# A change to a kernel

A Trainium2 kernel in Tile for eight cores. Each change is traced through the code before it is run; then its result is given, and at the end why.

## The inputs

From the reference program:

~~~python
D_MODEL = 2048
BATCH = 1
SEQ = 256
DEPTH = 2
N_MIXERS = 4
DEEPNORM_ALPHA = (2.0 * DEPTH) ** 0.25
DEEPNORM_BETA = (8.0 * DEPTH) ** -0.25
LN_EPS = 1e-5
D_FF = 4 * D_MODEL
NEG_INF = -1e30
LRU_WIDTH = D_MODEL
LRU_BLOCKS = 8
LRU_BLOCK_W = LRU_WIDTH // LRU_BLOCKS
CONV_WIDTH = 4
LRU_C = 8.0
ATTN_HEAD_DIM = 128
ATTN_HEADS = D_MODEL // ATTN_HEAD_DIM
MOBA_BLOCK = 256
MOBA_TOPK = 3
MOBA_Q_CHUNK = 16
ROPE_THETA = 500000.0
ROPE_DIM = ATTN_HEAD_DIM // 4
RWKV_HEAD_DIM = 64
RWKV_HEADS = D_MODEL // RWKV_HEAD_DIM
RWKV_DECAY_LORA = 96
RWKV_AAA_LORA = 96
RWKV_GATE_LORA = 256
RWKV_LNX_EPS = 64e-5
POOL_WINDOWS = (2, 4, 8, 16)
POOL_GROUPS = len(POOL_WINDOWS)
POOL_GROUP_W = D_MODEL // POOL_GROUPS
kernel_name = "hybrid_rglru_moba_rwkv7_pool_deepnorm"
~~~

The reference program's inputs, by name, type and shape, before any split over the cores:

~~~text
x: bfloat16 [1, 256, 2048]
ln_g: bfloat16 [2, 2, 2048]
ln_b: bfloat16 [2, 2, 2048]
mlp_w1: bfloat16 [2, 2048, 8192]
mlp_w2: bfloat16 [2, 8192, 2048]
rg_w_in: bfloat16 [1, 2048, 4096]
rg_conv_w: bfloat16 [1, 4, 2048]
rg_conv_b: bfloat16 [1, 2048]
rg_gate_a_w: bfloat16 [1, 8, 256, 256]
rg_gate_a_b: bfloat16 [1, 8, 256]
rg_gate_x_w: bfloat16 [1, 8, 256, 256]
rg_gate_x_b: bfloat16 [1, 8, 256]
rg_lambda: bfloat16 [1, 2048]
rg_w_out: bfloat16 [1, 2048, 2048]
moba_w_qkv: bfloat16 [1, 2048, 6144]
moba_w_out: bfloat16 [1, 2048, 2048]
rwkv_mu: bfloat16 [0, 6, 2048]
rwkv_w_rkv: bfloat16 [0, 3, 2048, 2048]
rwkv_w0: bfloat16 [0, 2048]
rwkv_w_w1: bfloat16 [0, 2048, 96]
rwkv_w_w2: bfloat16 [0, 96, 2048]
rwkv_a0: bfloat16 [0, 2048]
rwkv_a_w1: bfloat16 [0, 2048, 96]
rwkv_a_w2: bfloat16 [0, 96, 2048]
rwkv_g_w1: bfloat16 [0, 2048, 256]
rwkv_g_w2: bfloat16 [0, 256, 2048]
rwkv_k_k: bfloat16 [0, 2048]
rwkv_k_a: bfloat16 [0, 2048]
rwkv_r_k: bfloat16 [0, 32, 64]
rwkv_lnx_g: bfloat16 [0, 2048]
rwkv_lnx_b: bfloat16 [0, 2048]
rwkv_w_out: bfloat16 [0, 2048, 2048]
pool_w: bfloat16 [0, 4, 512, 512]
pool_scale: bfloat16 [0, 2048]
~~~

## The kernel

This version passes the check below.

~~~python
import numpy as np
import ml_dtypes
from contextlib import ExitStack
from concourse import mybir, bass
F32 = mybir.dt.float32
BF = mybir.dt.bfloat16
AF = mybir.ActivationFunctionType
OP = mybir.AluOpType
AX = mybir.AxisListType
M8 = ("core_a", "core_b", "hbm")
D = 2048
ALPHA = 4.0 ** 0.25
EPS = 1e-5
GR = [list(range(8))]
T = 256
NX = 30
def input_shard_spec():
    return {
        "x": (None, None, M8),
        "mlp_w1": (None, None, M8),
        "mlp_w2": (None, M8, None),
        "rg_conv_w": (None, None, M8),
        "rg_conv_b": (None, M8),
        "rg_gate_a_w": (None, M8, None, None),
        "rg_gate_a_b": (None, M8, None),
        "rg_gate_x_w": (None, M8, None, None),
        "rg_gate_x_b": (None, M8, None),
        "rg_lambda": (None, M8),
        "rg_w_out": (None, None, M8),
        "moba_w_out": (None, None, M8),
        "ln_g": (None, None, M8),
        "ln_b": (None, None, M8),
    }
def _consts():
    bf = np.zeros((128, 128 + 128 + 32), np.float32)
    bf[:, :128] = np.eye(128)
    i = np.arange(128)
    bf[:, 128:256] = np.where(i[None, :] <= i[:, None], 0.0, -1e30)
    for m in range(32):
        bf[(m + 16) % 32, 256 + m] = 1.0
    pos = np.arange(T, dtype=np.float32)
    inv = (np.float32(500000.0) ** (-np.arange(0, 32, 2, dtype=np.float32) / np.float32(32))).astype(np.float32)
    ang = (pos[:, None] * inv[None, :]).astype(np.float32)
    c, s = np.cos(ang).T, np.sin(ang).T
    f = np.zeros((32, 512), np.float32)
    f[:16, :T] = c
    f[16:, :T] = c
    f[:16, T:] = -s
    f[16:, T:] = s
    return bf.astype(ml_dtypes.bfloat16), f
def kernel(tc, ins, outs):
    nc = tc.nc
    ET = mybir.EngineType
    with tc.manual_schedule(engines={ET.PE, ET.Activation, ET.DVE, ET.Pool, ET.SP}):
        _body(tc, nc, ins, outs)
def _run(gen, hooks):
    for i, _ in enumerate(gen):
        for f in hooks.get(i, ()):
            f()
def _body(tc, nc, ins, outs):
    V, S, G, PE = nc.vector, nc.scalar, nc.gpsimd, nc.tensor
    out = outs[0]
    es = ExitStack()
    cpool = es.enter_context(tc.sbuf_pool(name="cst", bufs=1))
    wpool = es.enter_context(tc.sbuf_pool(name="wts", bufs=8))
    wk = es.enter_context(tc.sbuf_pool(name="wk", bufs=2))
    est = ExitStack()
    erl = est.enter_context(tc.sbuf_pool(name="erl", bufs=1))
    acc = es.enter_context(tc.psum_pool(name="acc", bufs=4))
    tps = es.enter_context(tc.psum_pool(name="tps", bufs=1))
    H = (0, 1)
    def e1(shape, dt, name):
        return erl.tile(shape, dt, name=name)
    def t1(shape, dt, name):
        return cpool.tile(shape, dt, name=name)
    def tpt(shape, dt=BF):
        return tps.tile(shape, dt, name="tp", bufs=2)
    def stt(shape, dt=F32):
        return tps.tile(shape, dt, name="st", bufs=1)
    def acct(shape, dt=F32):
        return acc.tile(shape, dt, name="acc")
    bfc, fc = _consts()
    bfc_d = nc.inline_tensor(bfc, name="bfc")
    fc_d = nc.inline_tensor(fc, name="fc")
    RX = {}
    for l in range(2):
        for h in range(2):
            RX["y", l, h] = t1([128, 8, 2, 128], BF, f"yall{l}{h}")
            RX["yr", l, h] = t1([128, 8, 256], BF, f"yr{l}{h}")
            for s_ in range(2):
                RX["z", l, s_, h] = t1([128, 8, 2, 130], BF, f"zall{l}{s_}{h}")
                RX["st", l, s_, h] = t1([8, 256], F32, f"st8{l}{s_}{h}")
    RX["gb"] = t1([2, 8, 256], BF, "gbrow")
    cc = es.enter_context(tc.collective(replica_groups=GR, shared_outs=[v[:] for v in RX.values()], sems=NX))
    nx = [0]
    def xch(dst, src, pattern, kind, acq=None):
        sem = cc.sems[nx[0]]
        nx[0] += 1
        inc = cc.remote_dma_broadcast_einops(dst, src, remote_sem=sem, **{kind: pattern})
        cc.wait_inc(sem, inc, acquire=[dst if acq is None else acq])
    DEP = mybir.DependencyInfo(mybir.DependencyClass.Sync, mybir.DependencyReason.DATA)
    hist = []
    KD = 3
    def wload(dst, src, after=None):
        i = nc.sync.dma_start(out=dst, in_=src)
        if after is not None:
            tc.add_manual_dep(i.ins, after.ins.name, DEP, reason="pace")
        if len(hist) >= KD:
            tc.add_manual_dep(i.ins, hist[-KD].ins.name, DEP, reason="pace")
        hist.append(i)
    xo_in = e1([128, 2, 256], BF, "xo_in")
    nc.sync.dma_start(out=xo_in[:], in_=ins["x"][0].rearrange("(h p) c -> p h c", p=128))
    cb = t1([128, 288], BF, "cb")
    nc.scalar.dma_start(out=cb[:], in_=bfc_d[:, :])
    ident = cb[:, 0:128]
    maskneg = cb[:, 128:256]
    rot = cb[:, 256:288]
    prm = e1([16, 128], BF, "prm")
    row = 0
    ptab = {}
    def flat(name):
        ap = ins[name]
        return ap[tuple([slice(None)] * len(ap.shape))].flatten()
    for name, n in (("rg_conv_w", 8), ("rg_lambda", 2), ("rg_conv_b", 2), ("rg_gate_a_b", 2), ("rg_gate_x_b", 2)):
        (nc.scalar if n == 8 else G).dma_start(out=prm[row:row + n, :], in_=flat(name).rearrange("(r p) -> r p", p=128))
        ptab[name] = row
        row += n
    S.preload_act_table_set("natural_log_exp_and_others")
    pid = nc.sync.partition_id()
    win = ins["rg_w_in"][0].rearrange("(k p) c -> p k c", p=128)
    wu = wpool.tile([128, 16, 256], BF, name="w")
    def wu_load(j):
        wload(wu[:, 4 * j:4 * j + 4, :], win[:, 4 * j:4 * j + 4, bass.ds(pid * 256 + 2048, 256)])
    wu_load(0)
    wu_load(1)
    jw = t1([128, 512], BF, "jw")
    V.memset(jw[:], 0.0)
    ones = t1([128, 1], BF, "ones")
    V.memset(ones[:], 1.0)
    ones8 = t1([8, 128], F32, "ones8")
    V.memset(ones8[:], 1.0)
    cst = t1([128, 2], F32, "cstc")
    V.memset(cst[:, 0:1], 1e-18)
    V.memset(cst[:, 1:2], float(np.log(0.5)))
    us = e1([128, 2, T + 4], BF, "us")
    V.memset(us[:, :, 0:4], 0.0)
    junk = tps.tile([128, 512], F32, name="junk", bufs=1)
    def warm(n):
        for _ in range(n):
            PE.matmul(junk[:], jw[:, 0:128], jw[:], start=True, stop=True)
    xT = [RX["yr", 1, h] for h in H]
    xTo = [e1([128, 256], BF, f"xTo{h}") for h in H]
    xtp = []
    warm(4)
    for h in H:
        tp = tpt([128, 256])
        for kk in range(2):
            PE.transpose(tp[:, kk * 128:(kk + 1) * 128], xo_in[:, h, kk * 128:(kk + 1) * 128], ident)
        V.tensor_copy(xTo[h][:], tp[:])
        xch(xT[h][:], xTo[h][:], "R p f -> S p R f", "repeat")
        xtp.append(tp)
    xtrig = cc.last_trigger
    xo = t1([128, 2, T], F32, "xo")
    for h in H:
        V.tensor_scalar(xo[:, :, h * 128:(h + 1) * 128], xtp[h][:].rearrange("p (a t) -> p a t", a=2), ALPHA, None, OP.mult)
    prm2 = e1([16, 128], BF, "prm2")
    G.dma_start(out=prm2[0:8, :], in_=flat("ln_g").rearrange("(r p) -> r p", p=128))
    G.dma_start(out=prm2[8:16, :], in_=flat("ln_b").rearrange("(r p) -> r p", p=128))
    gbs = e1([2, 256], BF, "gbs")
    G.dma_start(out=gbs[0:1, :], in_=ins["ln_g"][1, 1:2, :])
    G.dma_start(out=gbs[1:2, :], in_=ins["ln_b"][1, 1:2, :])
    wga = e1([128, 2, 256], BF, "wga")
    wgx = e1([128, 2, 256], BF, "wgx")
    wu_load(2)
    wu_load(3)
    wload(wga[:], ins["rg_gate_a_w"][0, 0].rearrange("(k p) c -> p k c", p=128), after=xtrig)
    wload(wgx[:], ins["rg_gate_x_w"][0, 0].rearrange("(k p) c -> p k c", p=128))
    wg = wpool.tile([128, 16, 256], BF, name="w")
    for j in range(4):
        wload(wg[:, 4 * j:4 * j + 4, :], win[:, 4 * j:4 * j + 4, bass.ds(pid * 256, 256)])
    def load_wo(ap):
        w = wpool.tile([128, 16, 256], BF, name="w")
        r = ap.rearrange("(k p) c -> p k c", p=128)
        for j in range(4):
            wload(w[:, 4 * j:4 * j + 4, :], r[:, 4 * j:4 * j + 4, :])
        return w
    def load_w1(l, chunks=range(4), after=None):
        r = ins["mlp_w1"][l].rearrange("(k p) c -> p k c", p=128)
        ws = []
        for j in chunks:
            w = wpool.tile([128, 16, 256], BF, name="w")
            for i in range(4):
                wload(w[:, 4 * i:4 * i + 4, :], r[:, 4 * i:4 * i + 4, 256 * j:256 * j + 256], after=after)
                after = None
            ws.append(w)
        return ws
    def load_w2(l):
        r = ins["mlp_w2"][l].rearrange("(k p) c -> p k c", p=128)
        ws = []
        for j in range(4):
            w = wpool.tile([128, 8, 512], BF, name="w")
            for i in range(4):
                wload(w[:, 2 * i:2 * i + 2, :], r[:, 2 * i:2 * i + 2, 512 * j:512 * j + 512])
            ws.append(w)
        return ws
    def load_qkv():
        r = ins["moba_w_qkv"][0].rearrange("(k p) c -> p k c", p=128)
        ws = []
        for j in range(3):
            w = wpool.tile([128, 16, 256], BF, name="w")
            for i in range(4):
                wload(w[:, 4 * i:4 * i + 4, :], r[:, 4 * i:4 * i + 4, bass.ds(pid * 256 + 2048 * j, 256)])
            ws.append(w)
        return ws
    wo0 = load_wo(ins["rg_w_out"][0])
    fcs = t1([32, 512], F32, "fcs")
    nc.sync.dma_start(out=fcs[:], in_=fc_d[:, :])
    w1_0 = load_w1(0, range(0, 2))
    pp = stt([128, 16], BF)
    pr_ = e1([128, 16], F32, "pr_")
    lt = e1([128, 12], F32, "lt")
    chalf = e1([128, 2], F32, "chalf")
    diag = e1([128, 8, 128], BF, "diag")
    cw = ptab["rg_conv_w"]
    def rg_params():
        PE.transpose(pp[:], prm[:], ident[0:16, 0:16])
        V.tensor_copy(pr_[:], pp[:])
        lam = pr_[:, ptab["rg_lambda"]:ptab["rg_lambda"] + 2]
        V.tensor_scalar(lt[:, 0:2], lam, -1.0, 0.0, OP.mult, OP.max)
        V.tensor_scalar(lt[:, 2:4], lam, -1.0, None, OP.mult)
        V.tensor_tensor(lt[:, 2:4], lt[:, 2:4], lam, OP.min)
        S.activation(lt[:, 4:6], lt[:, 2:4], AF.Exp)
        S.activation(lt[:, 6:8], lt[:, 4:6], AF.Ln, bias=1.0)
        S.preload_act_table_set("exp_and_others")
        for i in range(8):
            V.tensor_scalar(diag[:, i, :], ident, pr_[:, cw + i:cw + i + 1], None, OP.mult)
        V.tensor_tensor(lt[:, 8:10], lt[:, 0:2], lt[:, 6:8], OP.add)
        V.tensor_scalar(chalf[:], lt[:, 8:10], -4.0, None, OP.mult)
    pp2 = stt([128, 16], BF)
    pc = t1([128, 16], F32, "pc")
    pca = t1([128, 16], F32, "pca")
    pgg = t1([128, 12], F32, "pgg")
    pay = {}
    gxo = t1([128, 2, T], F32, "gxo")
    def ln_params():
        PE.transpose(pp2[:], prm2[:], ident[0:16, 0:16])
        V.tensor_copy(pc[:], pp2[:])
        V.tensor_scalar(pca[:], pc[:], ALPHA, None, OP.mult)
        V.tensor_tensor(pgg[:, 0:6], pca[:, 0:6], pc[:, 2:8], OP.mult)
        V.tensor_tensor(pgg[:, 6:12], pca[:, 8:14], pc[:, 2:8], OP.mult)
        xch(RX["gb"][:], gbs[:], "R p f -> S p R f", "repeat")
        for kk in range(2):
            G.tensor_scalar(gxo[:, kk, :], xo[:, kk, :], pc[:, kk:kk + 1], None, OP.mult)
        for l in range(2):
            for s_ in range(2):
                o = (l * 2 + s_) * 2
                for h in H:
                    p = t1([128, 2, 130], BF, f"pay{l}{s_}{h}")
                    G.tensor_copy(p[:, :, 128:129], pc[:, o:o + 2].unsqueeze(2))
                    G.tensor_copy(p[:, :, 129:130], pc[:, 8 + o:10 + o].unsqueeze(2))
                    pay[l, s_, h] = p
    def et(name, dt=F32):
        return [e1([128, 2, 128], dt, f"{name}{h}") for h in H]
    uc, ub, tt = et("uc"), et("ub", BF), [e1([128, 4, 128], F32, f"tt{h}") for h in H]
    a_, th, a2, bx, hh, sq, gl, la = (et(n) for n in ("a_", "th", "a2", "bx", "hh", "sq", "gl", "la"))
    up, gp = [None, None], [None, None]
    def rowsel(r):
        return ident[0:16, r:r + 1].broadcast_to((16, 128))
    def inproj(dst, w, h):
        P = acct([128, 2, 128])
        dst[h] = P
        for m in range(2):
            for k in range(16):
                PE.matmul(P[:, m, :], w[:, k, m * 128:(m + 1) * 128], xT[h][:, k // 2, (k % 2) * 128:(k % 2 + 1) * 128], start=(k == 0), stop=(k == 15))
                if k % 8 == 7:
                    yield
    def conv(h):
        P = acct([128, 2, 128])
        for m in range(2):
            for j in range(4):
                PE.matmul(P[:, m, :], diag[:, 2 * j + m, :], us[:, m, 1 + j + 128 * h:129 + j + 128 * h], start=(j == 0), stop=False)
            PE.matmul(P[:, m, :], prm[:], rowsel(ptab["rg_conv_b"] + m), start=False, stop=True)
        S.copy(ub[h][:], P[:])
        V.tensor_copy(uc[h][:], P[:])
    def gates(h):
        P = acct([128, 4, 128])
        for g, w in enumerate((wga, wgx)):
            for m in range(2):
                d = P[:, 2 * g + m, :]
                for k in range(2):
                    PE.matmul(d, w[:, k, m * 128:(m + 1) * 128], ub[h][:, k, :], start=(k == 0), stop=False)
                PE.matmul(d, prm[:], rowsel(ptab["rg_gate_a_b"] + 2 * g + m), start=False, stop=True)
        S.activation(tt[h][:], P[:], AF.Tanh, scale=0.5)
        for m in range(2):
            V.tensor_scalar(la[h][:, m, :], tt[h][:, m, :], chalf[:, m:m + 1], chalf[:, m:m + 1], OP.mult, OP.add)
        S.activation(a_[h][:], la[h][:], AF.Exp)
        S.activation(th[h][:], la[h][:], AF.Tanh, scale=-1.0)
        V.scalar_tensor_tensor(bx[h][:], tt[h][:, 2:4, :], 1.0, uc[h][:], OP.add, OP.mult)
    def lru_a(h):
        V.tensor_tensor(a2[h][:], a_[h][:], a_[h][:], OP.mult)
        V.scalar_tensor_tensor(th[h][:], a2[h][:], 1.0, th[h][:], OP.add, OP.mult)
    def lru_b(h):
        S.activation(th[h][:], th[h][:], AF.Ln, bias=cst[:, 0:1])
        S.activation(th[h][:], th[h][:], AF.Exp, scale=0.5, bias=cst[:, 1:2])
        V.tensor_tensor(bx[h][:], bx[h][:], th[h][:], OP.mult)
        for m in range(2):
            init = 0.0 if h == 0 else hh[0][:, m, 127:128]
            V.tensor_tensor_scan(hh[h][:, m, :], a_[h][:, m, :], bx[h][:, m, :], init, OP.mult, OP.add)
    K2 = 0.7978845608028654
    def gelu_a(h):
        S.activation(sq[h][:], gp[h][:], AF.Square)
        V.tensor_scalar(sq[h][:], sq[h][:], -2 * 0.044715 * K2, -2 * K2, OP.mult, OP.add)
        V.tensor_tensor(sq[h][:], sq[h][:], gp[h][:], OP.mult)
        V.tensor_scalar(sq[h][:], sq[h][:], 80.0, None, OP.min)
    def gelu_b(h):
        S.activation(sq[h][:], sq[h][:], AF.Exp)
        S.activation(sq[h][:], sq[h][:], AF.Ln, bias=1.0)
        S.activation(sq[h][:], sq[h][:], AF.Exp, scale=-1.0)
        V.tensor_tensor(gl[h][:], sq[h][:], gp[h][:], OP.mult)
    yb = [wk.tile([128, 2, 128], BF, name="yb") for _ in H]
    def y_send(h):
        V.tensor_tensor(yb[h][:], gl[h][:], hh[h][:], OP.mult)
        xch(RX["y", 0, h][:], yb[h][:], "R p k t -> S p R k t", "repeat")
    warm(9)
    _run(inproj(up, wu, 0), {0: [rg_params]})
    S.copy(us[:, :, 4:132], up[0][:])
    _run(inproj(up, wu, 1), {0: [lambda: conv(0)], 1: [lambda: gates(0)]})
    V.tensor_copy(us[:, :, 132:260], up[1][:])
    lru_a(0)
    _run(inproj(gp, wg, 0), {0: [lambda: conv(1)], 1: [lambda: gates(1)]})
    gelu_a(0)
    S.preload_act_table_set("natural_log_exp_and_others")
    lru_a(1)
    _run(inproj(gp, wg, 1), {0: [ln_params]})
    warm(22)
    lru_b(0)
    gelu_b(0)
    y_send(0)
    gelu_a(1)
    lru_b(1)
    gelu_b(1)
    y_send(1)
    est.close()
    lt_ = es.enter_context(tc.sbuf_pool(name="late", bufs=2, reuse_waits="tile"))
    def lng(l, s, kk):
        c = (l * 2 + s) * 2 + kk
        return pc[:, c:c + 1]
    zt = {}
    stb = {}
    xab = {}
    def send_z(Pw, Pm, gres, res, l, s, h):
        p = pay[l, s, h]
        for m in range(2):
            V.scalar_tensor_tensor(p[:, m, 0:128], Pm(m), lng(l, s, m), gres[:, m, :], OP.mult, OP.add)
        xch(RX["z", l, s, h][:], p[:], "R p k f -> S p R k f", "repeat")
        z = wk.tile([128, 2, 128], F32, name="z", bufs=4)
        zt[l, s, h] = z
        zz = wk.tile([128, 2, 2, 128], BF, name="zz")
        V.tensor_tensor(z[:], Pw, res[:], OP.add)
        S.copy(zz[:, :, 0, :], z[:])
        S.activation(zz[:, :, 1, :], z[:], AF.Square)
        return zz
    def send_st(zz, l, s, h):
        sp = stt([1, 256])
        for kk in range(2):
            PE.matmul(sp[:], ones[:], zz[:, kk].rearrange("p a t -> p (a t)"), start=(kk == 0), stop=(kk == 1))
        sr = wk.tile([1, 256], F32, name="sr")
        S.copy(sr[:], sp[:])
        xch(RX["st", l, s, h][:], sr[:], "R p f -> S (R p) f", "repeat")
    def stats(l, s, h):
        tp_ = stt([128, 2, 128])
        PE.matmul(tp_[:].rearrange("p a t -> p (a t)"), ones8[:], RX["st", l, s, h][:], start=True, stop=True)
        nm = wk.tile([128, 128], F32, name="nm")
        rs = wk.tile([128, 128], F32, name="rs")
        m2 = wk.tile([128, 128], F32, name="m2")
        V.tensor_scalar(nm[:], tp_[:, 0, :], -1.0 / D, None, OP.mult)
        V.tensor_tensor(m2[:], nm[:], nm[:], OP.mult)
        V.scalar_tensor_tensor(rs[:], tp_[:, 1, :], 1.0 / D, m2[:], OP.mult, OP.subtract)
        V.tensor_scalar(rs[:], rs[:], 0.0, EPS, OP.max, OP.add)
        S.activation(rs[:], rs[:], AF.Ln)
        S.activation(rs[:], rs[:], AF.Exp, scale=-0.5)
        stb[l, s, h] = (nm, rs)
    def own_norm(l, s, h):
        z = zt[l, s, h]
        nm, rs = stb[l, s, h]
        xa = wk.tile([128, 2, 128], F32, name="xa", bufs=3)
        ga = wk.tile([128, 2, 128], F32, name="ga", bufs=3)
        G.tensor_tensor(z[:], z[:], nm[:].unsqueeze(1).broadcast_to((128, 2, 128)), OP.add)
        G.tensor_tensor(z[:], z[:], rs[:].unsqueeze(1).broadcast_to((128, 2, 128)), OP.mult)
        o = (l * 2 + s) * 2
        for kk in range(2):
            c = o + kk
            G.tensor_scalar(xa[:, kk, :], z[:, kk, :], pca[:, c:c + 1], pca[:, 8 + c:9 + c], OP.mult, OP.add)
            G.tensor_scalar(ga[:, kk, :], z[:, kk, :], pgg[:, c:c + 1], pgg[:, 6 + c:7 + c], OP.mult, OP.add)
        xab[l, s, h] = (xa, ga)
    def fold(P, nm, rs):
        gb = wk.tile([128, 2], F32, name="gb", bufs=4)
        S.copy(gb[:], P[:, 128:130])
        t = wk.tile([128, 128], F32, name="ft", bufs=3)
        V.scalar_tensor_tensor(t[:], nm[:], gb[:, 0:1], P[:, 0:128], OP.mult, OP.add)
        V.tensor_tensor(t[:], t[:], rs[:], OP.mult)
        return t, gb[:, 1:2]
    def out_proj(wo, yall, box):
        P = acct([128, 2, 128])
        box.append(P)
        for m in range(2):
            for k in range(16):
                PE.matmul(P[:, m, :], wo[:, k, m * 128:(m + 1) * 128], yall[:, k // 2, k % 2, :], start=(k == 0), stop=(k == 15))
            yield
    hTs, yrs = {}, {}
    def mlp1(ws, l, order):
        for h in H:
            hTs[l, h] = lt_.tile([128, 8, 128], BF, name="hT")
        pf, pa = [], []
        def drain(keep):
            while pf and (l, 0, pf[0][1]) in stb:
                P, h, m = pf.pop(0)
                t, b = fold(P, *stb[l, 0, h])
                pa.append((t, b, h, m))
            while len(pa) > keep:
                t, b, h, m = pa.pop(0)
                r = wk.tile([128, 128], F32, name="fr", bufs=3)
                S.activation(r[:], t[:], AF.Relu, bias=b)
                S.activation(hTs[l, h][:, m, :], r[:], AF.Square)
        for h, m in order:
            za = RX["z", l, 0, h]
            P = acct([128, 130])
            for k in range(16):
                PE.matmul(P[:], ws[m // 2][:, k, (m % 2) * 128:(m % 2 + 1) * 128], za[:, k // 2, k % 2, :], start=(k == 0), stop=(k == 15))
            pf.append((P, h, m))
            yield
            drain(1)
        drain(0)
    def mlp2(ws, l, h):
        hT = hTs[l, h]
        yp = lt_.tile([128, 16, 128], BF, name="yp")
        for g in range(4):
            P = acct([128, 4, 128])
            for i in range(4):
                m = 4 * g + i
                for k in range(8):
                    PE.matmul(P[:, i, :], ws[g][:, k, i * 128:(i + 1) * 128], hT[:, k, :], start=(k == 0), stop=(k == 7))
            if g % 2 == 0:
                V.tensor_copy(yp[:, 4 * g:4 * g + 4, :], P[:])
            else:
                S.copy(yp[:, 4 * g:4 * g + 4, :], P[:])
            if g == 3:
                xch(RX["yr", l, h][:], yp[:].rearrange("p (s m) t -> p s (m t)", s=8), "R p S f -> S p R f", "rearrange")
            yield
    zzb = {}
    def sum_send(l, h):
        yr = RX["yr", l, h]
        P = acct([128, 256])
        for r in range(8):
            PE.matmul(P[:], ident, yr[:, r, :], start=(r == 0), stop=(r == 7))
        xa, ga = xab[l, 0, h]
        zzb[l, 1, h] = send_z(P[:].rearrange("p (a t) -> p a t", a=2), lambda m: P[:, m * 128:(m + 1) * 128], ga, xa, l, 1, h)
    def proj_send(wo, l, h, mid=None):
        box = []
        _run(out_proj(wo, RX["y", l, h], box), {0: [mid] if mid else []})
        P = box[0]
        if l == 0:
            sl = slice(h * 128, (h + 1) * 128)
            ga, xa = gxo[:, :, sl], xo[:, :, sl]
        else:
            xa, ga = xab[0, 1, h]
            xa, ga = xa[:], ga[:]
        zzb[l, 0, h] = send_z(P[:], lambda m: P[:, m, :], ga, xa, l, 0, h)
    def st_send(l, s, h):
        send_st(zzb[l, s, h], l, s, h)
    proj_send(wo0, 0, 0)
    proj_send(wo0, 0, 1, lambda: st_send(0, 0, 0))
    w1_0 += load_w1(0, range(2, 4), after=cc.last_trigger)
    w2_0 = load_w2(0)
    wqkv = load_qkv()
    wo1 = load_wo(ins["moba_w_out"][0])
    w1_1 = load_w1(1)
    w2_1 = load_w2(1)
    A = [(0, m) for m in range(8)]
    B = [(1, m) for m in range(8)]
    _run(mlp1(w1_0, 0, A[0:4] + B[0:2] + A[4:6] + B[2:4] + A[6:8] + B[4:8]), {
        0: [lambda: st_send(0, 0, 1)],
        1: [lambda: stats(0, 0, 0)],
        4: [lambda: stats(0, 0, 1)],
        6: [lambda: own_norm(0, 0, 0)],
        9: [lambda: own_norm(0, 0, 1)]})
    _run(mlp2(w2_0, 0, 0), {})
    _run(mlp2(w2_0, 0, 1), {1: [lambda: sum_send(0, 0)], 2: [lambda: st_send(0, 1, 0)]})
    qk = lt_.tile([128, 4, T], BF, name="qk", bufs=1)
    vT = lt_.tile([128, 2, T], BF, name="vT", bufs=1)
    vv = lt_.tile([128, 2, 2, 128], BF, name="vv", bufs=1)
    SC = 128 ** -0.5
    def qkv(h, lag=0):
        pend, ap = [], []
        sl = slice(h * 128, (h + 1) * 128)
        za = RX["z", 0, 1, h]
        def act(dst, t, b):
            S.activation(dst, t[:], AF.Identity, bias=b)
        for j in range(6):
            P = acct([128, 130])
            w = wqkv[j // 2]
            m = j % 2
            for k in range(16):
                PE.matmul(P[:], w[:, k, m * 128:(m + 1) * 128], za[:, k // 2, k % 2, :], start=(k == 0), stop=(k == 15))
            yield
            pend.append((P, qk[:, j, sl] if j < 4 else vT[:, j - 4, sl]))
            while pend and (j >= lag):
                P, dst = pend.pop(0)
                t, b = fold(P, *stb[0, 1, h])
                ap.append((dst, t, b))
            while len(ap) > 1:
                act(*ap.pop(0))
        act(*ap.pop(0))
        yield
    def rope(h):
        sl = slice(h * 128, (h + 1) * 128)
        rp_ = stt([32, 4, 128])
        for j in range(4):
            PE.matmul(rp_[:, j, :], rot, qk[:, j, sl], start=True, stop=True)
        r1 = lt_.tile([32, 4, 128], F32, name="r1", bufs=1)
        r2 = lt_.tile([32, 4, 128], F32, name="r2", bufs=1)
        cosb = fcs[:, h * 128:(h + 1) * 128].unsqueeze(1).broadcast_to((32, 4, 128))
        sinb = fcs[:, T + h * 128:T + (h + 1) * 128].unsqueeze(1).broadcast_to((32, 4, 128))
        G.tensor_tensor(r1[:], qk[0:32, :, sl], cosb, OP.mult)
        V.tensor_tensor(r2[:], rp_[:], sinb, OP.mult)
        V.tensor_tensor(qk[0:32, :, sl], r1[:], r2[:], OP.add)
    def vtok(h):
        sl = slice(h * 128, (h + 1) * 128)
        tp = tpt([128, 2, 128])
        for i in range(2):
            PE.transpose(tp[:, i, :], vT[:, i, sl], ident)
        S.copy(vv[:, h], tp[:])
    pbs = {}
    def scores(h):
        sl = slice(h * 128, (h + 1) * 128)
        nk = (h + 1) * 128
        Sp = acct([128, 2, 256])
        for hd in range(2):
            for kb in range(h + 1):
                dst = Sp[:, hd, kb * 128:(kb + 1) * 128]
                last = kb == h
                PE.matmul(dst, qk[:, hd, sl], qk[:, 2 + hd, kb * 128:(kb + 1) * 128], start=True, stop=not last)
                if last:
                    PE.matmul(dst, ident, maskneg, start=False, stop=True)
        mx = lt_.tile([128, 2], F32, name="mx")
        V.tensor_reduce(mx[:], Sp[:, :, 0:nk], AX.X, OP.max)
        V.tensor_scalar(mx[:], mx[:], -SC, None, OP.mult)
        pr = lt_.tile([128, 2, 256], BF, name="pr", bufs=1)
        sm = lt_.tile([128, 2], F32, name="sm")
        for hd in range(2):
            S.activation(pr[:, hd, 0:nk], Sp[:, hd, 0:nk], AF.Exp, bias=mx[:, hd:hd + 1], scale=SC, accum_out=sm[:, hd:hd + 1])
        V.reciprocal(sm[:], sm[:])
        pb = lt_.tile([128, 2, 256], BF, name="pb", bufs=1)
        for hd in range(2):
            V.tensor_scalar(pb[:, hd, 0:nk], pr[:, hd, 0:nk], sm[:, hd:hd + 1], None, OP.mult)
        pbs[h] = pb
    pTs = {}
    def ptr(h):
        pb = pbs[h]
        pT = lt_.tile([128, 2, 2, 128], BF, name="pT")
        tp = tpt([128, 2, 2, 128])
        for hd in range(2):
            for kb in range(h + 1):
                PE.transpose(tp[:, hd, kb, :], pb[:, hd, kb * 128:(kb + 1) * 128], ident)
        V.tensor_copy(pT[:, :, 0:h + 1, :], tp[:, :, 0:h + 1, :])
        pTs[h] = pT
    def pv(h):
        pT = pTs[h]
        O = acct([128, 2, 128])
        for hd in range(2):
            for kb in range(h + 1):
                PE.matmul(O[:, hd, :], vv[:, kb, hd, :], pT[:, hd, kb, :], start=(kb == 0), stop=(kb == h))
        ob = wk.tile([128, 2, 128], BF, name="yb")
        S.copy(ob[:], O[:])
        xch(RX["y", 1, h][:], ob[:], "R p k t -> S p R k t", "repeat")
    _run(qkv(0), {0: [lambda: stats(0, 1, 0)], 2: [lambda: sum_send(0, 1)], 3: [lambda: st_send(0, 1, 1)], 5: [lambda: rope(0)]})
    own_norm(0, 1, 0)
    _run(qkv(1, 1), {0: [lambda: vtok(0), lambda: scores(0)], 1: [lambda: stats(0, 1, 1)], 2: [lambda: ptr(0)], 3: [lambda: pv(0)], 5: [lambda: rope(1)]})
    own_norm(0, 1, 1)
    scores(1)
    vtok(1)
    proj_send(wo1, 1, 0)
    ptr(1)
    st_send(1, 0, 0)
    pv(1)
    def outB():
        proj_send(wo1, 1, 1)
    _run(mlp1(w1_1, 1, A[0:5] + B[0:2] + A[5:8] + B[2:8]), {
        0: [lambda: stats(1, 0, 0), outB],
        2: [lambda: st_send(1, 0, 1)],
        5: [lambda: stats(1, 0, 1)],
        6: [lambda: own_norm(1, 0, 0)],
        9: [lambda: own_norm(1, 0, 1)]})
    _run(mlp2(w2_1, 1, 0), {})
    fcol = {}
    def fin_stats(h):
        st8 = RX["st", 1, 1, h]
        tp_ = stt([128, 2])
        for i in range(2):
            PE.matmul(tp_[:, i:i + 1], st8[:, i * 128:(i + 1) * 128], ones8[:, 0:1], start=True, stop=True)
        c = wk.tile([128, 6], F32, name="fc")
        cbf = wk.tile([128, 2], BF, name="fcb")
        V.tensor_scalar(c[:, 0:1], tp_[:, 0:1], -1.0 / D, None, OP.mult)
        V.tensor_tensor(c[:, 1:2], c[:, 0:1], c[:, 0:1], OP.mult)
        V.scalar_tensor_tensor(c[:, 2:3], tp_[:, 1:2], 1.0 / D, c[:, 1:2], OP.mult, OP.subtract)
        V.tensor_scalar(c[:, 2:3], c[:, 2:3], 0.0, EPS, OP.max, OP.add)
        S.activation(c[:, 3:4], c[:, 2:3], AF.Ln)
        S.activation(c[:, 4:5], c[:, 3:4], AF.Exp, scale=-0.5)
        S.activation(cbf[:, 1:2], c[:, 3:4], AF.Exp, scale=0.5)
        V.tensor_copy(cbf[:, 0:1], c[:, 0:1])
        tr = stt([2, 128], BF)
        PE.transpose(tr[:], cbf[:], ident)
        r = wk.tile([2, 128], BF, name="fr2")
        V.tensor_copy(r[:], tr[:])
        fcol[h] = (c[:, 4:5], r)
    def fin(h):
        za = RX["z", 1, 1, h]
        Ps = []
        for g in range(4):
            P = acct([128, 4, 128])
            for i in range(4):
                k = 4 * g + i
                PE.matmul(P[:, i, :], za[:, k // 2, k % 2, 0:128], ident, start=(i == 0), stop=False)
            Ps.append(P)
        fin_stats(h)
        rstd, r = fcol[h]
        ot = lt_.tile([128, 4, 512], BF, name="ot")
        gb = RX["gb"][:].rearrange("p r f -> p (r f)")
        for g in range(4):
            P = Ps[g]
            PE.matmul(P[:].rearrange("p a t -> p (a t)"), r[:], gb[:, g * 512:(g + 1) * 512], start=False, stop=True)
            if g % 2 == 0:
                V.tensor_scalar(ot[:, g, :], P[:].rearrange("p a t -> p (a t)"), rstd, None, OP.mult)
            else:
                S.activation(ot[:, g, :], P[:].rearrange("p a t -> p (a t)"), AF.Copy, scale=rstd)
            if g % 2 == 1:
                nc.sync.dma_start(out=out[0, h * 128:(h + 1) * 128, (g - 1) * 512:(g + 1) * 512], in_=ot[:, g - 1:g + 1, :].rearrange("p a f -> p (a f)"))
    _run(mlp2(w2_1, 1, 1), {1: [lambda: sum_send(1, 0)], 2: [lambda: st_send(1, 1, 0)]})
    fin(0)
    sum_send(1, 1)
    st_send(1, 1, 1)
    fin(1)
    es.close()
~~~

## The check

Each version is built for the chip and then run in the instruction-level simulator with its race detector on. The run must end, and the outputs must be finite and agree with the reference within bounds. A version can fail by a data race, a semaphore race, a deadlock, NaN or inf, wrong values, a read of memory that it has not written, or a refusal by the build. The simulator fills memory that was never written with NaN and refuses most reads of bytes that still belong to an earlier tile. Tile gives a tile its slot at its first write; tiles of one tag take their slots in the order in which the code first writes them, while other ready work may be reordered; a deadlock over slots is found when the kernel is built.

## Change 1, to the kernel above

~~~diff
--- before.py
+++ after.py
@@ -88,9 +88,12 @@
             RX["y", l, h] = t1([128, 8, 2, 128], BF, f"yall{l}{h}")
             RX["yr", l, h] = t1([128, 8, 256], BF, f"yr{l}{h}")
             for s_ in range(2):
+                if (l, s_) == (1, 1):
+                    RX["st", l, s_, h] = t1([128, 8, 6], F32, f"st8{l}{s_}{h}")
+                    RX["fin", h] = t1([128, 8, 256], BF, f"fin{h}")
+                    continue
                 RX["z", l, s_, h] = t1([128, 8, 2, 130], BF, f"zall{l}{s_}{h}")
                 RX["st", l, s_, h] = t1([8, 256], F32, f"st8{l}{s_}{h}")
-    RX["gb"] = t1([2, 8, 256], BF, "gbrow")
     cc = es.enter_context(tc.collective(replica_groups=GR, shared_outs=[v[:] for v in RX.values()], sems=NX))
     nx = [0]
     def xch(dst, src, pattern, kind, acq=None):
@@ -105,8 +108,8 @@
         i = nc.sync.dma_start(out=dst, in_=src)
         if after is not None:
             tc.add_manual_dep(i.ins, after.ins.name, DEP, reason="pace")
-        if len(hist) >= KD:
-            tc.add_manual_dep(i.ins, hist[-KD].ins.name, DEP, reason="pace")
+        if len(hist) >= KD + 1:
+            tc.add_manual_dep(i.ins, hist[-(KD if len(hist) > 4 else KD + 1)].ins.name, DEP, reason="pace")
         hist.append(i)
     xo_in = e1([128, 2, 256], BF, "xo_in")
     nc.sync.dma_start(out=xo_in[:], in_=ins["x"][0].rearrange("(h p) c -> p h c", p=128))
@@ -115,7 +118,8 @@
     ident = cb[:, 0:128]
     maskneg = cb[:, 128:256]
     rot = cb[:, 256:288]
-    prm = e1([16, 128], BF, "prm")
+    prm = e1([128, 128], BF, "prm")
+    V.memset(prm[:], 0.0)
     row = 0
     ptab = {}
     def flat(name):
@@ -131,10 +135,11 @@
     wu = wpool.tile([128, 16, 256], BF, name="w")
     def wu_load(j):
         wload(wu[:, 4 * j:4 * j + 4, :], win[:, 4 * j:4 * j + 4, bass.ds(pid * 256 + 2048, 256)])
-    wu_load(0)
-    wu_load(1)
+    for j in range(4):
+        wu_load(j)
     jw = t1([128, 512], BF, "jw")
     V.memset(jw[:], 0.0)
+    identf = t1([128, 128], F32, "identf")
     ones = t1([128, 1], BF, "ones")
     V.memset(ones[:], 1.0)
     ones8 = t1([8, 128], F32, "ones8")
@@ -171,8 +176,6 @@
     G.dma_start(out=gbs[1:2, :], in_=ins["ln_b"][1, 1:2, :])
     wga = e1([128, 2, 256], BF, "wga")
     wgx = e1([128, 2, 256], BF, "wgx")
-    wu_load(2)
-    wu_load(3)
     wload(wga[:], ins["rg_gate_a_w"][0, 0].rearrange("(k p) c -> p k c", p=128), after=xtrig)
     wload(wgx[:], ins["rg_gate_x_w"][0, 0].rearrange("(k p) c -> p k c", p=128))
     wg = wpool.tile([128, 16, 256], BF, name="w")
@@ -216,15 +219,16 @@
     fcs = t1([32, 512], F32, "fcs")
     nc.sync.dma_start(out=fcs[:], in_=fc_d[:, :])
     w1_0 = load_w1(0, range(0, 2))
-    pp = stt([128, 16], BF)
+    pp = stt([128, 128], BF)
     pr_ = e1([128, 16], F32, "pr_")
     lt = e1([128, 12], F32, "lt")
     chalf = e1([128, 2], F32, "chalf")
     diag = e1([128, 8, 128], BF, "diag")
     cw = ptab["rg_conv_w"]
     def rg_params():
-        PE.transpose(pp[:], prm[:], ident[0:16, 0:16])
-        V.tensor_copy(pr_[:], pp[:])
+        PE.transpose(pp[:], prm[:], ident)
+        V.tensor_copy(pr_[:], pp[:, 0:16])
+        V.tensor_copy(identf[:], ident)
         lam = pr_[:, ptab["rg_lambda"]:ptab["rg_lambda"] + 2]
         V.tensor_scalar(lt[:, 0:2], lam, -1.0, 0.0, OP.mult, OP.max)
         V.tensor_scalar(lt[:, 2:4], lam, -1.0, None, OP.mult)
@@ -239,33 +243,34 @@
     pp2 = stt([128, 16], BF)
     pc = t1([128, 16], F32, "pc")
     pca = t1([128, 16], F32, "pca")
-    pgg = t1([128, 12], F32, "pgg")
     pay = {}
-    gxo = t1([128, 2, T], F32, "gxo")
+    grow = t1([128, 2, 256], F32, "grow")
+    sel = e1([2, 2, 128], BF, "sel")
     def ln_params():
         PE.transpose(pp2[:], prm2[:], ident[0:16, 0:16])
         V.tensor_copy(pc[:], pp2[:])
         V.tensor_scalar(pca[:], pc[:], ALPHA, None, OP.mult)
-        V.tensor_tensor(pgg[:, 0:6], pca[:, 0:6], pc[:, 2:8], OP.mult)
-        V.tensor_tensor(pgg[:, 6:12], pca[:, 8:14], pc[:, 2:8], OP.mult)
-        xch(RX["gb"][:], gbs[:], "R p f -> S p R f", "repeat")
-        for kk in range(2):
-            G.tensor_scalar(gxo[:, kk, :], xo[:, kk, :], pc[:, kk:kk + 1], None, OP.mult)
-        for l in range(2):
-            for s_ in range(2):
-                o = (l * 2 + s_) * 2
-                for h in H:
-                    p = t1([128, 2, 130], BF, f"pay{l}{s_}{h}")
-                    G.tensor_copy(p[:, :, 128:129], pc[:, o:o + 2].unsqueeze(2))
-                    G.tensor_copy(p[:, :, 129:130], pc[:, 8 + o:10 + o].unsqueeze(2))
-                    pay[l, s_, h] = p
+        for l, s_ in ((0, 0), (0, 1), (1, 0)):
+            o = (l * 2 + s_) * 2
+            for h in H:
+                p = t1([128, 2, 130], BF, f"pay{l}{s_}{h}")
+                G.tensor_copy(p[:, :, 128:129], pc[:, o:o + 2].unsqueeze(2))
+                G.tensor_copy(p[:, :, 129:130], pc[:, 8 + o:10 + o].unsqueeze(2))
+                pay[l, s_, h] = p
+    def last_rows():
+        for i in range(2):
+            V.tensor_copy(sel[:, i, :], ident[0:2, i:i + 1].broadcast_to((2, 128)))
+        P = acct([128, 2, 256])
+        for i in range(2):
+            PE.matmul(P[:, i, :], sel[:, i, :], gbs[:], start=True, stop=True)
+        V.tensor_copy(grow[:], P[:])
     def et(name, dt=F32):
         return [e1([128, 2, 128], dt, f"{name}{h}") for h in H]
     uc, ub, tt = et("uc"), et("ub", BF), [e1([128, 4, 128], F32, f"tt{h}") for h in H]
     a_, th, a2, bx, hh, sq, gl, la = (et(n) for n in ("a_", "th", "a2", "bx", "hh", "sq", "gl", "la"))
     up, gp = [None, None], [None, None]
     def rowsel(r):
-        return ident[0:16, r:r + 1].broadcast_to((16, 128))
+        return ident[:, r:r + 1].broadcast_to((128, 128))
     def inproj(dst, w, h):
         P = acct([128, 2, 128])
         dst[h] = P
@@ -274,13 +279,13 @@
                 PE.matmul(P[:, m, :], w[:, k, m * 128:(m + 1) * 128], xT[h][:, k // 2, (k % 2) * 128:(k % 2 + 1) * 128], start=(k == 0), stop=(k == 15))
                 if k % 8 == 7:
                     yield
-    def conv(h):
+    def conv(h, e1_=None, e2_=None):
         P = acct([128, 2, 128])
         for m in range(2):
             for j in range(4):
                 PE.matmul(P[:, m, :], diag[:, 2 * j + m, :], us[:, m, 1 + j + 128 * h:129 + j + 128 * h], start=(j == 0), stop=False)
             PE.matmul(P[:, m, :], prm[:], rowsel(ptab["rg_conv_b"] + m), start=False, stop=True)
-        S.copy(ub[h][:], P[:])
+        (S.copy if h == 0 else V.tensor_copy)(ub[h][:], P[:])
         V.tensor_copy(uc[h][:], P[:])
     def gates(h):
         P = acct([128, 4, 128])
@@ -307,39 +312,53 @@
             init = 0.0 if h == 0 else hh[0][:, m, 127:128]
             V.tensor_tensor_scan(hh[h][:, m, :], a_[h][:, m, :], bx[h][:, m, :], init, OP.mult, OP.add)
     K2 = 0.7978845608028654
-    def gelu_a(h):
+    def gelu_a(h, c):
         S.activation(sq[h][:], gp[h][:], AF.Square)
-        V.tensor_scalar(sq[h][:], sq[h][:], -2 * 0.044715 * K2, -2 * K2, OP.mult, OP.add)
+        V.tensor_scalar(sq[h][:], sq[h][:], c * 0.044715 * K2, c * K2, OP.mult, OP.add)
         V.tensor_tensor(sq[h][:], sq[h][:], gp[h][:], OP.mult)
+    def gelu_exp(h):
         V.tensor_scalar(sq[h][:], sq[h][:], 80.0, None, OP.min)
-    def gelu_b(h):
         S.activation(sq[h][:], sq[h][:], AF.Exp)
         S.activation(sq[h][:], sq[h][:], AF.Ln, bias=1.0)
         S.activation(sq[h][:], sq[h][:], AF.Exp, scale=-1.0)
         V.tensor_tensor(gl[h][:], sq[h][:], gp[h][:], OP.mult)
+    def gelu_tanh(h):
+        S.activation(sq[h][:], sq[h][:], AF.Tanh)
+        V.scalar_tensor_tensor(gl[h][:], sq[h][:], 1.0, gp[h][:], OP.add, OP.mult)
     yb = [wk.tile([128, 2, 128], BF, name="yb") for _ in H]
     def y_send(h):
-        V.tensor_tensor(yb[h][:], gl[h][:], hh[h][:], OP.mult)
+        if h == 0:
+            V.tensor_tensor(yb[h][:], gl[h][:], hh[h][:], OP.mult)
+        else:
+            V.scalar_tensor_tensor(yb[h][:], gl[h][:], 0.5, hh[h][:], OP.mult, OP.mult)
         xch(RX["y", 0, h][:], yb[h][:], "R p k t -> S p R k t", "repeat")
+    def to_exp():
+        S.preload_act_table_set("natural_log_exp_and_others")
+    def first_half():
+        gelu_a(0, -2.0)
+        lru_b(0)
+        gelu_exp(0)
+        y_send(0)
+        S.preload_act_table_set("exp_and_others")
     warm(9)
-    _run(inproj(up, wu, 0), {0: [rg_params]})
+    _run(inproj(up, wu, 0), {})
     S.copy(us[:, :, 4:132], up[0][:])
-    _run(inproj(up, wu, 1), {0: [lambda: conv(0)], 1: [lambda: gates(0)]})
+    rg_params()
+    _run(inproj(up, wu, 1), {0: [lambda: conv(0)], 1: [lambda: gates(0), lambda: lru_a(0), to_exp]})
     V.tensor_copy(us[:, :, 132:260], up[1][:])
-    lru_a(0)
-    _run(inproj(gp, wg, 0), {0: [lambda: conv(1)], 1: [lambda: gates(1)]})
-    gelu_a(0)
-    S.preload_act_table_set("natural_log_exp_and_others")
+    _run(inproj(gp, wg, 0), {})
+    conv(1, V, G)
+    _run(inproj(gp, wg, 1), {0: [ln_params]})
+    first_half()
+    gates(1)
+    last_rows()
     lru_a(1)
-    _run(inproj(gp, wg, 1), {0: [ln_params]})
-    warm(22)
-    lru_b(0)
-    gelu_b(0)
-    y_send(0)
-    gelu_a(1)
+    gelu_a(1, 1.0)
+    gelu_tanh(1)
+    to_exp()
     lru_b(1)
-    gelu_b(1)
     y_send(1)
+    warm(16)
     est.close()
     lt_ = es.enter_context(tc.sbuf_pool(name="late", bufs=2, reuse_waits="tile"))
     def lng(l, s, kk):
@@ -348,17 +367,17 @@
     zt = {}
     stb = {}
     xab = {}
-    def send_z(Pw, Pm, gres, res, l, s, h):
+    def send_z(P, l, s, h):
         p = pay[l, s, h]
-        for m in range(2):
-            V.scalar_tensor_tensor(p[:, m, 0:128], Pm(m), lng(l, s, m), gres[:, m, :], OP.mult, OP.add)
+        o = (l * 2 + s) * 2
+        V.tensor_tensor(p[:, :, 0:128], P, pc[:, o:o + 2].unsqueeze(2).broadcast_to((128, 2, 128)), OP.mult)
         xch(RX["z", l, s, h][:], p[:], "R p k f -> S p R k f", "repeat")
         z = wk.tile([128, 2, 128], F32, name="z", bufs=4)
         zt[l, s, h] = z
         zz = wk.tile([128, 2, 2, 128], BF, name="zz")
-        V.tensor_tensor(z[:], Pw, res[:], OP.add)
-        S.copy(zz[:, :, 0, :], z[:])
-        S.activation(zz[:, :, 1, :], z[:], AF.Square)
+        S.copy(zz[:, :, 0, :], P)
+        S.activation(zz[:, :, 1, :], P, AF.Square)
+        S.copy(z[:], P)
         return zz
     def send_st(zz, l, s, h):
         sp = stt([1, 256])
@@ -384,15 +403,13 @@
         z = zt[l, s, h]
         nm, rs = stb[l, s, h]
         xa = wk.tile([128, 2, 128], F32, name="xa", bufs=3)
-        ga = wk.tile([128, 2, 128], F32, name="ga", bufs=3)
         G.tensor_tensor(z[:], z[:], nm[:].unsqueeze(1).broadcast_to((128, 2, 128)), OP.add)
         G.tensor_tensor(z[:], z[:], rs[:].unsqueeze(1).broadcast_to((128, 2, 128)), OP.mult)
         o = (l * 2 + s) * 2
         for kk in range(2):
             c = o + kk
             G.tensor_scalar(xa[:, kk, :], z[:, kk, :], pca[:, c:c + 1], pca[:, 8 + c:9 + c], OP.mult, OP.add)
-            G.tensor_scalar(ga[:, kk, :], z[:, kk, :], pgg[:, c:c + 1], pgg[:, 6 + c:7 + c], OP.mult, OP.add)
-        xab[l, s, h] = (xa, ga)
+        xab[l, s, h] = xa
     def fold(P, nm, rs):
         gb = wk.tile([128, 2], F32, name="gb", bufs=4)
         S.copy(gb[:], P[:, 128:130])
@@ -400,13 +417,6 @@
         V.scalar_tensor_tensor(t[:], nm[:], gb[:, 0:1], P[:, 0:128], OP.mult, OP.add)
         V.tensor_tensor(t[:], t[:], rs[:], OP.mult)
         return t, gb[:, 1:2]
-    def out_proj(wo, yall, box):
-        P = acct([128, 2, 128])
-        box.append(P)
-        for m in range(2):
-            for k in range(16):
-                PE.matmul(P[:, m, :], wo[:, k, m * 128:(m + 1) * 128], yall[:, k // 2, k % 2, :], start=(k == 0), stop=(k == 15))
-            yield
     hTs, yrs = {}, {}
     def mlp1(ws, l, order):
         for h in H:
@@ -450,38 +460,40 @@
     zzb = {}
     def sum_send(l, h):
         yr = RX["yr", l, h]
-        P = acct([128, 256])
+        xa = xab[l, 0, h]
+        P = acct([128, 2, 128])
+        Pf = P[:].rearrange("p a t -> p (a t)")
+        for kk in range(2):
+            PE.matmul(P[:, kk, :], identf[:], xa[:, kk, :], start=(kk == 0), stop=False)
         for r in range(8):
-            PE.matmul(P[:], ident, yr[:, r, :], start=(r == 0), stop=(r == 7))
-        xa, ga = xab[l, 0, h]
-        zzb[l, 1, h] = send_z(P[:].rearrange("p (a t) -> p a t", a=2), lambda m: P[:, m * 128:(m + 1) * 128], ga, xa, l, 1, h)
+            PE.matmul(Pf, ident, yr[:, r, :], start=False, stop=(r == 7))
+        zzb[l, 1, h] = send_z(P[:], l, 1, h)
     def proj_send(wo, l, h, mid=None):
-        box = []
-        _run(out_proj(wo, RX["y", l, h], box), {0: [mid] if mid else []})
-        P = box[0]
-        if l == 0:
-            sl = slice(h * 128, (h + 1) * 128)
-            ga, xa = gxo[:, :, sl], xo[:, :, sl]
-        else:
-            xa, ga = xab[0, 1, h]
-            xa, ga = xa[:], ga[:]
-        zzb[l, 0, h] = send_z(P[:], lambda m: P[:, m, :], ga, xa, l, 0, h)
+        yall = RX["y", l, h]
+        res = xo[:, :, h * 128:(h + 1) * 128] if l == 0 else xab[0, 1, h][:]
+        P = acct([128, 2, 128])
+        for m in range(2):
+            PE.matmul(P[:, m, :], identf[:], res[:, m, :], start=True, stop=False)
+            for k in range(16):
+                PE.matmul(P[:, m, :], wo[:, k, m * 128:(m + 1) * 128], yall[:, k // 2, k % 2, :], start=False, stop=(k == 15))
+            if m == 0 and mid:
+                mid()
+        zzb[l, 0, h] = send_z(P[:], l, 0, h)
     def st_send(l, s, h):
         send_st(zzb[l, s, h], l, s, h)
+    A = [(0, m) for m in range(8)]
+    B = [(1, m) for m in range(8)]
     proj_send(wo0, 0, 0)
-    proj_send(wo0, 0, 1, lambda: st_send(0, 0, 0))
+    warm(4)
+    st_send(0, 0, 0)
     w1_0 += load_w1(0, range(2, 4), after=cc.last_trigger)
     w2_0 = load_w2(0)
     wqkv = load_qkv()
     wo1 = load_wo(ins["moba_w_out"][0])
-    w1_1 = load_w1(1)
-    w2_1 = load_w2(1)
-    A = [(0, m) for m in range(8)]
-    B = [(1, m) for m in range(8)]
-    _run(mlp1(w1_0, 0, A[0:4] + B[0:2] + A[4:6] + B[2:4] + A[6:8] + B[4:8]), {
-        0: [lambda: st_send(0, 0, 1)],
-        1: [lambda: stats(0, 0, 0)],
-        4: [lambda: stats(0, 0, 1)],
+    _run(mlp1(w1_0, 0, A[0:5] + B[0:2] + A[5:8] + B[2:8]), {
+        0: [lambda: stats(0, 0, 0), lambda: proj_send(wo0, 0, 1)],
+        1: [lambda: st_send(0, 0, 1)],
+        5: [lambda: stats(0, 0, 1)],
         6: [lambda: own_norm(0, 0, 0)],
         9: [lambda: own_norm(0, 0, 1)]})
     _run(mlp2(w2_0, 0, 0), {})
@@ -575,69 +587,63 @@
         xch(RX["y", 1, h][:], ob[:], "R p k t -> S p R k t", "repeat")
     _run(qkv(0), {0: [lambda: stats(0, 1, 0)], 2: [lambda: sum_send(0, 1)], 3: [lambda: st_send(0, 1, 1)], 5: [lambda: rope(0)]})
     own_norm(0, 1, 0)
-    _run(qkv(1, 1), {0: [lambda: vtok(0), lambda: scores(0)], 1: [lambda: stats(0, 1, 1)], 2: [lambda: ptr(0)], 3: [lambda: pv(0)], 5: [lambda: rope(1)]})
-    own_norm(0, 1, 1)
+    w1_1 = load_w1(1, range(0, 2))
+    _run(qkv(1, 1), {0: [lambda: stats(0, 1, 1)], 1: [lambda: vtok(0), lambda: scores(0)], 3: [lambda: ptr(0)], 4: [lambda: pv(0), lambda: rope(1)]})
     scores(1)
     vtok(1)
+    own_norm(0, 1, 1)
     proj_send(wo1, 1, 0)
     ptr(1)
+    pv(1)
     st_send(1, 0, 0)
-    pv(1)
+    w1_1 += load_w1(1, range(2, 4), after=cc.last_trigger)
+    w2_1 = load_w2(1)
     def outB():
         proj_send(wo1, 1, 1)
     _run(mlp1(w1_1, 1, A[0:5] + B[0:2] + A[5:8] + B[2:8]), {
         0: [lambda: stats(1, 0, 0), outB],
-        2: [lambda: st_send(1, 0, 1)],
+        1: [lambda: st_send(1, 0, 1)],
         5: [lambda: stats(1, 0, 1)],
         6: [lambda: own_norm(1, 0, 0)],
         9: [lambda: own_norm(1, 0, 1)]})
     _run(mlp2(w2_1, 1, 0), {})
-    fcol = {}
-    def fin_stats(h):
-        st8 = RX["st", 1, 1, h]
-        tp_ = stt([128, 2])
-        for i in range(2):
-            PE.matmul(tp_[:, i:i + 1], st8[:, i * 128:(i + 1) * 128], ones8[:, 0:1], start=True, stop=True)
-        c = wk.tile([128, 6], F32, name="fc")
-        cbf = wk.tile([128, 2], BF, name="fcb")
-        V.tensor_scalar(c[:, 0:1], tp_[:, 0:1], -1.0 / D, None, OP.mult)
-        V.tensor_tensor(c[:, 1:2], c[:, 0:1], c[:, 0:1], OP.mult)
-        V.scalar_tensor_tensor(c[:, 2:3], tp_[:, 1:2], 1.0 / D, c[:, 1:2], OP.mult, OP.subtract)
-        V.tensor_scalar(c[:, 2:3], c[:, 2:3], 0.0, EPS, OP.max, OP.add)
-        S.activation(c[:, 3:4], c[:, 2:3], AF.Ln)
-        S.activation(c[:, 4:5], c[:, 3:4], AF.Exp, scale=-0.5)
-        S.activation(cbf[:, 1:2], c[:, 3:4], AF.Exp, scale=0.5)
-        V.tensor_copy(cbf[:, 0:1], c[:, 0:1])
-        tr = stt([2, 128], BF)
-        PE.transpose(tr[:], cbf[:], ident)
-        r = wk.tile([2, 128], BF, name="fr2")
-        V.tensor_copy(r[:], tr[:])
-        fcol[h] = (c[:, 4:5], r)
-    def fin(h):
-        za = RX["z", 1, 1, h]
-        Ps = []
-        for g in range(4):
-            P = acct([128, 4, 128])
-            for i in range(4):
-                k = 4 * g + i
-                PE.matmul(P[:, i, :], za[:, k // 2, k % 2, 0:128], ident, start=(i == 0), stop=False)
-            Ps.append(P)
-        fin_stats(h)
-        rstd, r = fcol[h]
-        ot = lt_.tile([128, 4, 512], BF, name="ot")
-        gb = RX["gb"][:].rearrange("p r f -> p (r f)")
-        for g in range(4):
-            P = Ps[g]
-            PE.matmul(P[:].rearrange("p a t -> p (a t)"), r[:], gb[:, g * 512:(g + 1) * 512], start=False, stop=True)
-            if g % 2 == 0:
-                V.tensor_scalar(ot[:, g, :], P[:].rearrange("p a t -> p (a t)"), rstd, None, OP.mult)
-            else:
-                S.activation(ot[:, g, :], P[:].rearrange("p a t -> p (a t)"), AF.Copy, scale=rstd)
-            if g % 2 == 1:
-                nc.sync.dma_start(out=out[0, h * 128:(h + 1) * 128, (g - 1) * 512:(g + 1) * 512], in_=ot[:, g - 1:g + 1, :].rearrange("p a f -> p (a f)"))
-    _run(mlp2(w2_1, 1, 1), {1: [lambda: sum_send(1, 0)], 2: [lambda: st_send(1, 1, 0)]})
-    fin(0)
-    sum_send(1, 1)
-    st_send(1, 1, 1)
-    fin(1)
+    fz = {}
+    def last_sum(h):
+        yr = RX["yr", 1, h]
+        xa = xab[1, 0, h]
+        P = acct([128, 256])
+        n = 0
+        for kk in range(2):
+            PE.matmul(P[:, kk * 128:(kk + 1) * 128], xa[:, kk, :], identf[:], start=(kk == 0), stop=False)
+        for r in range(8):
+            for kk in range(2):
+                n += 1
+                PE.matmul(P[:, kk * 128:(kk + 1) * 128], yr[:, r, kk * 128:(kk + 1) * 128], ident, start=False, stop=(n == 16))
+        bs = wk.tile([128, 6], F32, name="bs")
+        V.bn_stats(bs[:], P[:])
+        xch(RX["st", 1, 1, h][:], bs[:], "R p f -> S p R f", "repeat")
+        zg = wk.tile([128, 256], F32, name="zg")
+        V.tensor_tensor(zg[:], P[:], grow[:, 0, :], OP.mult)
+        fz[h] = zg
+    def last_norm(h):
+        zg = fz[h]
+        c = wk.tile([128, 4], F32, name="fc")
+        V.bn_aggr(c[:, 0:2], RX["st", 1, 1, h][:].rearrange("p r f -> p (r f)"))
+        V.tensor_scalar(c[:, 1:2], c[:, 1:2], 0.0, EPS, OP.max, OP.add)
+        S.activation(c[:, 2:3], c[:, 1:2], AF.Ln)
+        S.activation(c[:, 2:3], c[:, 2:3], AF.Exp, scale=-0.5)
+        V.scalar_tensor_tensor(c[:, 3:4], c[:, 0:1], -1.0, c[:, 2:3], OP.mult, OP.mult)
+        t = wk.tile([128, 256], F32, name="lt1")
+        V.scalar_tensor_tensor(t[:], grow[:, 0, :], c[:, 3:4], grow[:, 1, :], OP.mult, OP.add)
+        o = wk.tile([128, 256], BF, name="lo")
+        V.scalar_tensor_tensor(o[:], zg[:], c[:, 2:3], t[:], OP.mult, OP.add)
+        xch(RX["fin", h][:], o[:], "R p f -> S p R f", "repeat")
+    def last_store(h):
+        nc.sync.dma_start(out=out[0, h * 128:(h + 1) * 128, :], in_=RX["fin", h][:].rearrange("p r f -> p (r f)"))
+    _run(mlp2(w2_1, 1, 1), {1: [lambda: last_sum(0)], 2: [lambda: last_norm(0)]})
+    last_store(0)
+    warm(5)
+    last_sum(1)
+    last_norm(1)
+    last_store(1)
     es.close()
~~~

### Trace

1. Hunks in diff order.
- `RX`: for (1,1), `z` is gone, `st` becomes [128,8,6] F32, `fin` [128,8,256] BF is added, and `gb` is dropped.
- `wload`: the pacing index changes.
- `prm` becomes [128,128] with a memset. All four `wu_load` calls move earlier. `identf` is added.
- `pp` becomes [128,128]; `rg_params` uses the full `ident`.
- `ln_params` loses `pgg`, `gxo` and the `gb` exchange. `last_rows`, `grow` and `sel` are new.
- `rowsel` is 128 rows wide. The copy engine in `conv` varies. Gelu is split into exp and tanh forms and the phase-one order changes.
- `send_z`, `own_norm`, `sum_send` and `proj_send` put the residual on PE through `identf`; `out_proj` and `ga` go.
- The l=0 MLP hooks, `qkv(1, 1)` hooks, `w1_1`/`w2_1` load positions and `pv(1)` position change.
- The final stage becomes `last_sum`, `last_norm` and `last_store`.

2. Space. Per partition, the constants drop two `z` (2 x 4160 B), `gb` (4096), `gxo` (2048), two `pay` (1040) and two old `st` (2048). They gain `fin` (8192), `st` (384), `identf` (512) and `grow` (2048). Work tiles lose `ga` (3072) and gain `bs`, `zg`, `lt1` and `lo`, a few KiB. Growth is small. PSUM is still 4 `acc` + 2 `tp` + 1 `st` + 1 `junk` = 8 banks.

3. Exchange semaphores. Does the count fit `NX = 30`? Now: x 2, y 4, z 6, st 8, yr 4, fin 2 = 26. Each `xch` takes a fresh `cc.sems[nx[0]]`, so none is shared.

4. Pacing. With four entries in `hist`, the index is `hist[-4]`, entry 0; with five it is `hist[-3]`, entry 2. All are earlier loads, so no cycle arises. `wga` still waits for `xtrig`, whose source `xTo` is made from `xo_in`, which loads earlier.

5. `prm` at 128 rows. Are rows 16..127 read unwritten? `V.memset(prm[:], 0.0)` covers them before the row DMAs. In `conv`, sum_k prm[k,c]*ident[k,r] gives prm[r,c], and the zero rows add nothing. `pr_` takes `pp[:, 0:16]`.

6. Phase one. `acc` tiles in order are up0, up1, conv0, gates0, gp0, conv1, gp1, gates1, last_rows. gp0 can follow up0 after `S.copy(us...)`, and gp0's last reader, in `first_half`, is coded before `gates(1)`. Conv(1) reads `us` columns up to 259, written by `V.tensor_copy(us[:, :, 132:260], up[1][:])`. For h=1, gl = (tanh+1)*x and the send multiplies by 0.5, which is the tanh gelu. `to_exp` precedes each Ln, and `first_half` ends by preloading the Tanh set.

7. `last_rows`. `sel[k,i,:]` is delta(k,i), so each product broadcasts row i of `gbs`. The two starts write disjoint columns, and each is a complete group; the Trainium skill's PSUM page says a start clears bits, not data.

8. Residual on PE. `sum_send`: kk=0 starts and clears the bank's bits, kk=1 has `start=False` onto clear bits and overwrites, then the `yr` products add over 256 columns. `proj_send`: m=1's start comes after m=0 finishes, so m=0's data stay. `identf` is written in `rg_params`, before any use. In `send_z`, P already holds the residual, so P*g equals the old payload. The `tensor_tensor` has one PSUM input, which is legal for VectorE.

9. Weight slots. `wo0` is tile 3, and tile 11 (`w2_0[3]`) reuses its slot; that load is traced before `proj_send(wo0, 0, 1)`. Is this a cycle? PE first needs only `w1_0[0]`, tile 4, loaded earlier on SP, then runs that projection, which waits on y data and not on SP. SP stalls and resumes. `w2_1[3]`, tile 23, waits likewise for `wo1` (tile 15), freed in `outB`.

10. l=0 MLP. Trip 0 yields, then `stats(0, 0, 0)` and the projection run. B0 is index 5, where `stats(0, 0, 1)` runs before its drain; `st_send(0, 0, 1)` was at 1. At most a few of the four banks are open.

11. `qkv(1, 1)`, hooks by hand. In each trip the order is matmuls, `yield`, `pend.append`, folds if `j >= lag`, then `while len(ap) > 1: act(...)`. `_run` calls hook i at yield i, before the rest of trip i.
- j=0: `stats(0, 1, 1)`; pend=[0], no fold.
- j=1: `vtok(0)`, `scores(0)`; two pending banks plus `Sp` make 3 of 4. Folds 0 and 1; act 0; ap=[1].
- j=2: act 1; ap=[2].
- j=3: `ptr(0)`; act 2; ap=[3].
- j=4: yield 4 calls `pv(0), rope(1)`. Only after it does the body fold 4 and run act 3.

12. What does `rope(1)` read at that point? `PE.matmul(rp_[:, j, :], rot, qk[:, j, sl], ...)` for j=0..3 with sl=128:256. Columns 0, 1 and 2 of this half are written. `qk[:, 3, 128:256]` is not: its sole producer so far would be `act(dst, t, b)` for j=3, issued after hook 4. `G.tensor_tensor(r1[:], qk[0:32, :, sl], cosb, OP.mult)` reads the same bytes. `qkv(0)` wrote only 0:128, and `qk` has one tile, `bufs=1`, with no memset. Tracking dependencies cannot help, since the write is later in the code than the read and would be ordered after it.

13. The old hook was 5: by yield 5, trip 4 had run act 3. `rope(0)` still uses index 5 of `qkv(0)` and is sound. For h=1 the late act would also overwrite rows 0:32 with an unrotated second-head key, but the unwritten read comes first.

14. Final stage. `last_sum` gives token-major [128,256] sums, with `xa` as stationary and the first start clearing the bank. `bn_stats` gives 6 values per core, so `bn_aggr` sees 48. `last_norm` computes zg*rstd - mean*rstd*g + b. The Trainium skill does not say how `bn_aggr` takes a flat 48; nothing printed refutes it.

15. Weighing. Slots, semaphores and accumulation flags close. The read of `qk[:, 3, 128:256]` at hook 4 is certain on every schedule, because the program order itself puts it before the write. The late pool lies where the closed `erl` pool was, so the bytes are another tile's leavings or never written. The forecast is a refused uninitialised read in `rope(1)`, with NaN in the scores as the weaker alternative.

Verdict before the run: it reads memory that it has not written, or goes out of bounds (chance of passing: 4 in 100).

### Result

The version read memory that it had not written, or went out of bounds.

~~~text
concourse.bass_interp.WorkerFailure: Worker process crashed during simulation: 1 (exit code 1), 2 (exit code 1), 3 (exit code 1), 4 (exit code 1), 5 (exit code 1), 6 (exit code 1), 7 (exit code 1), 8 (exit code 1)
Worker 1 raised RuntimeError: Attempt to read data for sbuf tensor qk_1461 (id: 169) accessed memory that's potentially conflicting with
- tt1_241 (line 73, id: 65)
(The other workers' errors are in this exception's `raised`, and on stderr.)
~~~

## Trying a fix

Steps 11 to 13 found it: `qk_1461` (id 169) is the `qk` whose `qk[:, 3, 128:256]` hook 4 reads too early, and `tt1_241` (id 65, line 73, the `e1` helper) is the closed pool's tile beneath. `rope(1)` must follow act 3, so yield 5 is its first sound place.

~~~diff
--- before.py
+++ after.py
@@ -589,5 +589,5 @@
     own_norm(0, 1, 0)
     w1_1 = load_w1(1, range(0, 2))
-    _run(qkv(1, 1), {0: [lambda: stats(0, 1, 1)], 1: [lambda: vtok(0), lambda: scores(0)], 3: [lambda: ptr(0)], 4: [lambda: pv(0), lambda: rope(1)]})
+    _run(qkv(1, 1), {0: [lambda: stats(0, 1, 1)], 1: [lambda: vtok(0), lambda: scores(0)], 3: [lambda: ptr(0)], 4: [lambda: pv(0)], 5: [lambda: rope(1)]})
     scores(1)
     vtok(1)
~~~

At yield 5, trip 4 has folded column 4 and run act 3, so all four `qk` columns of the second half are written before `rope(1)`. `scores(1)` still follows it. No tile, semaphore or bank is added; `pv(0)` keeps its hook. What remains is a fault hidden behind the first in code not yet reached, chiefly the new `bn_aggr` ending, and the values. Slots and accumulation flags close on recount, which favours a pass. Chance of passing: 87 in 100.

The patched version passed the check.

The pass confirms that `rope(1)` at hook 5 finds the column written; the patched version was not run on a chip. It cures the fault: `rope(1)` now comes after act 3 in the code, so its reads wait for that write, and no dependency is added by hand. It gives up one part of the change, `rope(1)` one hook earlier beside `pv(0)`. Emptying `ap` at the end of trip 3 could have kept hook 4. The other hunks passed only together, so none is proven alone.

## Why change 1 failed

The rule that decides the case is the check's: most reads of bytes that still belong to an earlier tile are refused, and those in `rope(1)` are among them. The order comes from the code: `_run` calls a hook at its `yield`, before that trip's remaining acts. Before the change, hook 5 protected both reads in `rope(1)`.

A chip would be harmed too (not run): the late `act` would overwrite rows 0:32 with an unrotated second-head key, and `scores(1)` would use it.

The trace in hindsight. The forecast was right. Step 12 decided it, on the trips counted in step 11. Three side claims do not hold, and none bears on the fault. Step 1: "All four `wu_load` calls move earlier". Only `wu_load(2)` and `wu_load(3)` move; the new loop leaves the first two where they were. Step 2: "Growth is small". Its own figures shrink: the constants drop 17552 bytes and gain 11136, and the new work tiles, less `ga`, add back only about 2 KiB. Step 6: "`to_exp` precedes each Ln". The Ln in `rg_params` runs before any `to_exp`; the early `S.preload_act_table_set("natural_log_exp_and_others")` covers it. Step 14 left open how `bn_aggr` takes 48 values; the patched version keeps that code and passed, which settles it for the simulator. The patched version also keeps the exchange count, slots and accumulation flags that the trace closed.

To carry over. When a hook is moved earlier in a generator that holds back its last result, list what is still queued at that `yield` and check whether the hook reads or rewrites the bytes it will write.
